# A change to a kernel

A Trainium2 kernel in Tile. Each change is traced through the code before it is run; then its result is given, and at the end why.

## The inputs

From the reference program:

~~~python
D_MODEL = 1024
BATCH = 1
SEQ = 512
DEPTH = 1
CTX_LEN = 256
GRID_W = 64
EPS = 1e-6
N_MOD = 9
D_FF = 2816
GLA_HEADS = 4
GLA_DK = D_MODEL // 8
GLA_DV = D_MODEL // 4
GLA_RANK = 16
GLA_TAU = 16.0
GLA_CHUNK = 64
DIFF_HEADS = 8
DIFF_DH = D_MODEL // 16
Q_BLOCK = 128
ROPE_BASE = 10000.0
GLA_QK = GLA_HEADS * GLA_DK
GLA_V = GLA_HEADS * GLA_DV
DIFF_QK = DIFF_HEADS * 2 * DIFF_DH
DIFF_V = DIFF_HEADS * 2 * DIFF_DH
IN_SPLITS = (GLA_QK, GLA_QK, GLA_V, GLA_V, 2 * GLA_RANK, DIFF_QK, DIFF_QK, DIFF_V, 2 * D_MODEL)
IN_COLS = 2 * GLA_QK + 2 * GLA_V + 2 * GLA_RANK + 2 * DIFF_QK + DIFF_V + 2 * D_MODEL
kernel_name = 'hybrid_gla_diffattn_macaron_dit'
_drawn_inputs = setup_inputs
def setup_inputs(seed: int = 0) -> dict:
    key = jax.random.key(seed)
    ks = jax.random.split(key, 30)
    f32 = jnp.float32
    def nrm(k, shape, scale):
        return jax.random.normal(k, shape, f32) * scale
    def gain(k, shape):
        return 1.0 + 0.02 * jax.random.normal(k, shape, f32)
    L = DEPTH
    return {
        'x': nrm(ks[0], (BATCH, SEQ, D_MODEL), 1.0),
        'c': nrm(ks[1], (BATCH, D_MODEL), 1.0),
        'ctx': nrm(ks[2], (BATCH, CTX_LEN, D_MODEL), 1.0),
        'c_ctx': nrm(ks[3], (D_MODEL,), 1.0),
        'w_ada': nrm(ks[4], (L, D_MODEL, N_MOD * D_MODEL), 0.5 * D_MODEL ** -0.5),
        'b_ada': nrm(ks[5], (L, N_MOD * D_MODEL), 0.02),
        'ffn1_norm': gain(ks[6], (L, D_MODEL)),
        'ffn1_w1': nrm(ks[7], (L, D_MODEL, D_FF), D_MODEL ** -0.5),
        'ffn1_w3': nrm(ks[8], (L, D_MODEL, D_FF), D_MODEL ** -0.5),
        'ffn1_w2': nrm(ks[9], (L, D_FF, D_MODEL), D_FF ** -0.5),
        'mix_norm': gain(ks[10], (L, D_MODEL)),
        'w_in': nrm(ks[11], (L, D_MODEL, IN_COLS), D_MODEL ** -0.5),
        'gla_gate_w2': nrm(ks[12], (L, 2, GLA_RANK, GLA_QK), GLA_RANK ** -0.5),
        'gla_gate_b': nrm(ks[13], (L, 2, GLA_QK), 0.1),
        'gla_out_norm': gain(ks[14], (L, GLA_V)),
        'diff_lambda': nrm(ks[15], (L, 4, DIFF_DH), 0.1),
        'diff_out_norm': gain(ks[16], (L, DIFF_V)),
        'w_branch_gla': nrm(ks[17], (L, GLA_V, D_MODEL), GLA_V ** -0.5),
        'w_branch_diff': nrm(ks[18], (L, DIFF_V, D_MODEL), DIFF_V ** -0.5),
        'w_out': nrm(ks[19], (L, D_MODEL, D_MODEL), D_MODEL ** -0.5),
        'ffn2_norm': gain(ks[20], (L, D_MODEL)),
        'ffn2_w1': nrm(ks[21], (L, D_MODEL, D_FF), D_MODEL ** -0.5),
        'ffn2_w3': nrm(ks[22], (L, D_MODEL, D_FF), D_MODEL ** -0.5),
        'ffn2_w2': nrm(ks[23], (L, D_FF, D_MODEL), D_FF ** -0.5),
        'final_norm': gain(ks[24], (D_MODEL,)),
    }
def setup_inputs(seed=0):
    import zlib
    import numpy as np
    out = dict(_drawn_inputs(seed))
    spreads = {}
    factors = {'ffn1_norm': 8.0,
     'mix_norm': 8.0,
     'gla_gate_w2': 2.75,
     'gla_gate_b': 8.0,
     'gla_out_norm': 25.507,
     'diff_lambda': 4.778,
     'diff_out_norm': 64.0,
     'ffn2_norm': 33.562,
     'final_norm': 8.032}
    for name, (base, spread) in spreads.items():
        noise = np.random.default_rng([zlib.crc32(name.encode()), seed]).standard_normal(out[name].shape)
        drawn = base * np.exp(spread * noise) if base else spread * noise
        out[name] = jnp.asarray(drawn.astype(out[name].dtype))
    for name, factor in factors.items():
        out[name] = (out[name] * factor).astype(out[name].dtype)
    return out
~~~

## The kernel

This version passes the check below. Parts that the changes do not touch are left out, as marked.

~~~python
import math
from contextlib import ExitStack
import numpy as np
import concourse.bass as bass
import concourse.tile as tile
from concourse import mybir
from concourse.masks import make_identity
F32 = mybir.dt.float32
F32R = mybir.dt.float32r
I32 = mybir.dt.int32
U8 = mybir.dt.uint8
AF = mybir.ActivationFunctionType
ALU = mybir.AluOpType
AX = mybir.AxisListType
PSUM = bass.MemoryType.PSUM
DRAM = bass.MemoryType.DRAM
P = 128
D = 1024
KT = D // P
TL = 512
TC = 256
T = TL + TC
# ... lines 23 to 29 stand in the diff
DH = 8
NL = 7
CK = 128
NCK = TL // CK
CW = CK + 1
PW = NCK * CW + TC + 1
C0 = NCK * CW
WPRI = 30
RB, WB = 2, 3
NH = 5
HN = TL // 2
HF = [(0, HN), (HN, HN)]
LAM_INIT = 0.8 - 0.6 * math.exp(-0.3 * 0)
V_BADA = 0
V_FFN1 = 72
V_MIX = 80
V_FFN2 = 88
# ... lines 47 to 50 left out
VW = 128
def layer(tc, a, out, dump=None, stop=None):
    nc = tc.nc
    V, S, G, PE, SY = nc.vector, nc.scalar, nc.gpsimd, nc.tensor, nc.sync
    es = ExitStack()
    def pool(name, bufs=1, **kw):
        return es.enter_context(tc.tile_pool(name=name, bufs=bufs, **kw))
# ... lines 58 to 69 left out
    def u(s):
        uid[0] += 1
        return f"{s}{uid[0]}"
# ... lines 73 to 78 left out
    V.memset(ones, 1.0)
    vec = cst.tile([P, VW], F32, name="vec")
    SY.dma_start(vec, a["vecs"])
    mods = cst.tile([P, 72, 2], F32, name="mods")
    modA = cst.tile([P, 5, KT], F32, name="modA")
    loaded = [None]
    def wload(src, w=1024, eng=None, hold=None):
        pl, n, wt = (*hold, w) if hold else (wp, WB, 1024)
        raw = wp.tile([P, 1024], F32, tag="raw", name=u("raw"), bufs=RB)
        hi = pl.tile([P, wt], F32R, tag="whi", name=u("whi"), bufs=n)
        lo = pl.tile([P, wt], F32R, tag="wlo", name=u("wlo"), bufs=n)
        with tc.high_priority(offset=WPRI):
            SY.dma_start(raw[:, :w], src)
            S.activation(hi[:, :w], raw[:, :w], AF.Copy)
            ld = (eng or V).tensor_tensor(lo[:, :w], raw[:, :w], hi[:, :w].bitcast(F32), op=ALU.subtract)
        loaded[0] = ld.ins
        return hi, lo
# ... lines 96 to 104 stand in the diff
            V.scalar_tensor_tensor(jk, w, 1.0, sc[:, i, :], op0=ALU.mult, op1=ALU.mult,
                                   accum_out=mods[:, j, i:i + 1])
    def ada_bias(m0, m1, which):
        for i in which:
            V.tensor_tensor(mods[:, m0 * 8:m1 * 8, i], mods[:, m0 * 8:m1 * 8, i],
                            vec[:, V_BADA + m0 * 8:V_BADA + m1 * 8], op=ALU.add)
    def mod_scale(dst, gv, m, i):
        V.scalar_tensor_tensor(modA[:, dst, :], mods[:, m * 8:m * 8 + 8, i], 1.0,
                               vec[:, gv:gv + KT], op0=ALU.add, op1=ALU.mult)
    def halves(ap):
        return ap.rearrange("p (t n) -> p t n", t=2)
    def newton(pool_, y, v, shp, tag):
        t = pool_.tile(shp, F32, tag=tag + "t", name=u("nt"))
        V.tensor_scalar(y.bitcast(I32), v.bitcast(I32), 1, None, op0=ALU.logical_shift_right)
        V.tensor_scalar(y.bitcast(I32), y.bitcast(I32), -1, 0x5F3759DF, op0=ALU.mult, op1=ALU.add)
        for _ in range(3):
            V.scalar_tensor_tensor(t, y, -0.5, y, op0=ALU.mult, op1=ALU.mult)
            V.tensor_tensor(t, t, v, op=ALU.mult)
            V.scalar_tensor_tensor(y, t, 1.5, y, op0=ALU.add, op1=ALU.mult)
    class Rms:
        def __init__(self, pool_, n):
            self.p, self.n, self.c = pool_, n, 0
            self.acc = pool_.tile([P, n], F32, tag="acc", name=u("acc"), bufs=2)
# ... lines 128 to 133 left out
        def add(self, ap, eng=V):
            sq = self.square()
            S.activation(sq, ap, AF.Square)
            if 1 < self.c < KT:
                eng.tensor_tensor(self.acc, self.acc, sq, op=ALU.add)
        def add2(self, ap, ap2):
# ... lines 140 to 142 left out
            G.tensor_tensor(halves(sq[:, n:]), ap2, ap2, op=ALU.mult)
# ... lines 144 to 146 left out
        def scale(self, start=None):
            nt = self.n // P
            pv = sm(u("pv"))
            with tc.issue_after(start) if start else ExitStack():
                for t in range(nt):
                    for i, q in enumerate((self.acc, self.sq)):
                        PE.matmul(pv[:, t:t + 1], q[:, t * P:(t + 1) * P], ones[:, 0:1], start=i == 0, stop=i == 1)
            v = self.p.tile([P, nt], F32, tag="rv", name=u("v"), bufs=2)
            y = self.p.tile([P, nt], F32, tag="ry", name=u("y"), bufs=2)
            V.tensor_scalar(v, pv[:, :nt], 1.0 / D, EPS, op0=ALU.mult, op1=ALU.add)
            newton(self.p, y, v, [P, nt], "nw")
            return y
        def finish(self, R, start=None, after=None):
            if not callable(R):
                R = lambda t, R=R: R[:, t * P:(t + 1) * P]
            nt = self.n // P
            y = self.scale(start)
            with tc.issue_after(after()) if after else ExitStack():
                for t in range(nt):
                    dg = self.p.tile([P, P], F32, tag="dg", name=u("dg"), bufs=3)
                    V.tensor_scalar(dg, ident, y[:, t:t + 1], None, op0=ALU.mult)
                    mm = PE.matmul(R(t), ones, dg, start=True, stop=True)
            return mm.ins
    def mod_h(pool_, x_, R, k, m, i, ai, hh, hl):
        n = x_.shape[-1]
        h = pool_.tile([P, n], F32, tag="h", name=u("h"), bufs=2)
        sh = mods[:, m * 8 + k, i:i + 1]
        V.scalar_tensor_tensor(h, x_, modA[:, ai, k:k + 1], R, op0=ALU.mult, op1=ALU.mult)
        S.activation(hh, h, AF.Identity, bias=sh)
        V.scalar_tensor_tensor(hl, h, sh, hh.bitcast(F32), op0=ALU.add, op1=ALU.subtract)
# ... lines 177 to 187 left out
    def mm_k(dst, w, h, k, segs):
        wh, wl = w
        ks = slice(k * P, (k + 1) * P)
        for o0, n in segs:
            PE.matmul(dst(o0, n), wl[:, ks], h.at(0, k, o0, n), start=(k == 0), stop=False)
        for i in (1, 0):
            for o0, n in segs:
                mm = PE.matmul(dst(o0, n), wh[:, ks], h.at(i, k, o0, n), start=False,
                               stop=(k == KT - 1 and i == 0))
        return mm.ins
    class Ffn:
        def __init__(self, w13, w2, h, segs):
            self.w13, self.w2, self.h, self.segs = w13, w2, h, segs
            self.tot = sum(n for _, n in segs)
            self.ring = {}
        def psum(self):
# ... lines 204 to 206 left out
        def up(self, f):
            pts, ds = self.psum()
            for i in range(2):
                w = wload(self.w13[f, i])
# ... lines 211 to 213 left out
        def act(self, f, pts):
            fp, parts = self.fp, [(0, self.tot)] if f < NF - 1 else HF
            s, g = [fp.tile([P, self.tot], F32, tag=t, name=u(t), bufs=2) for t in ("s", "g")]
            gh, gl = [fp.tile([P, self.tot], F32R, tag=t, name=u(t), bufs=8) for t in ("gh", "gl")]
# ... lines 218 to 220 left out
            for o0, n in parts:
                sl = slice(o0, o0 + n)
                self.mark = V.tensor_tensor(g[:, sl], s[:, sl], pts[1][:, sl], op=ALU.mult).ins
                S.activation(gh[:, sl], g[:, sl], AF.Copy)
                V.tensor_tensor(gl[:, sl], g[:, sl], gh[:, sl].bitcast(F32), op=ALU.subtract)
            self.ring[f] = (gh, gl)
        def down_w(self, f0, nf, m, eng=None, hold=None):
            off = f0 * D + m * nf * P
            return wload(self.w2[:, off:off + nf * P], nf * P, eng, hold)
        def down(self, f0, nf, m, parts, w=None):
            wh, wl = w or self.down_w(f0, nf, m)
            for x_, o0, n, gt in parts:
                pt = gm(u("dn"))
                for j in range(nf):
                    ks = slice(j * P, (j + 1) * P)
                    gh, gl = self.ring[f0 + j]
                    mm3(pt[:, :n], wh[:, ks], wl[:, ks], gh[:, o0:o0 + n], gl[:, o0:o0 + n], j == 0, j == nf - 1)
                mm = V.scalar_tensor_tensor(x_, pt[:, :n], gt, x_, op0=ALU.mult, op1=ALU.add)
            return mm.ins
        def run(self, first, parts, extra=None):
            prev = None
            for f0, nf in CHUNKS:
                for j in range(nf):
                    if f0 + j >= first:
                        self.up(f0 + j)
                    mark = self.mark
                    if j == 0 and prev is not None:
                        for m in range(KT):
                            mark = self.down(*prev, m, parts(m))
                    if extra is not None:
                        with tc.issue_after(mark):
# ... lines 252 to 266 stand in the diff
    HT = [(0, TH), (TH, TH)]
    h1 = Parts(B)
    h1.at = lambda i, k, o0, n: B[k // 4 * 2 + o0 // TH][i][:, k % 4, :]
    def psum2():
        t = [big(u("h13")) for _ in range(2)]
        return t, [(lambda o0, n, q=q: q[:, o0 // TH * 512:o0 // TH * 512 + TH]) for q in t]
    with tc.tile_pool(name="st", bufs=1) as sp_:
        scT = sp_.tile([P, KT, 32], F32, name="scT")
        V.memset(scT, 0.0)
        SY.dma_start(scT[:, :, 0:2], a["cT"])
        for k in range(0, KT, 2):
            SY.dma_start(xT[:, k:k + 2], a["x"][:, k:k + 2])
        S.activation(scT[:, :, 0:2], scT[:, :, 0:2], AF.Silu)
        xlat, xctx = xT[:, :, :, :LH], xT[:, :, :, LH:]
        r1 = Rms(sp_, T)
        for k in range(KT):
            r1.add2(xlat[:, k], xctx[:, k])
        pts, ds = psum2()
        ws = []
        R = gm(u("R")), gm(u("R"))
        ars = {}
        def ada_sum(k):
            aw = sp_.tile([P, KT, 256], F32, tag="aw", name=u("aw"), bufs=5)
            SY.dma_start(aw, a["ada01"][k])
            if k == 0:
                ws.extend(wload(w13[0, i], eng=G) for i in range(2))
            pa = sm(u("pa"))
            for kk in range(KT):
                g = 32 * (kk % 4)
                mm = PE.matmul(pa[g:g + 32, :256], scT[:, kk, :], aw[:, kk, :], start=kk < 4, stop=kk >= 4,
                               tile_position=(0, g))
            ars[k] = sp_.tile([P, 256], F32, tag="ar", name=u("ar"), bufs=3)
            S.activation(ars[k], pa[:, :256], AF.Copy)
            return mm.ins
        def ada_mods(k):
            pm = sm(u("pm"))
            for q in range(2):
                PE.transpose(pm[:, q * P:(q + 1) * P], ars[k][:, q * P:(q + 1) * P], ident)
            mt = sp_.tile([P, 2, 2], F32, tag="mt", name=u("mt"), bufs=3)
            V.tensor_reduce(mt, pm[:, :256].rearrange("p (q g i) -> p q i g", q=2, g=4)[:, :, 0:2, :], axis=AX.X,
                            op=ALU.add)
            for q in range(2):
                G.tensor_scalar(mods[:, 8 * q + k, :], mt[:, q, :],
                                vec[:, V_BADA + 8 * q + k:V_BADA + 8 * q + k + 1], None, op0=ALU.add)
            G.tensor_scalar(modA[:, 0:2, k], mods[:, 8 + k, :], 1.0, vec[:, V_FFN1 + k:V_FFN1 + k + 1],
                            op0=ALU.add, op1=ALU.mult)
        def ahead():
            ada_sum(0)
            ada_mods(0)
            return ada_sum(1)
        def tok(k):
            for i, (x_, R_) in enumerate(((xlat[:, k], R[0]), (xctx[:, k], R[1][:, :TC]))):
                V.scalar_tensor_tensor(x_, x_, modA[:, i, k:k + 1], halves(R_), op0=ALU.mult, op1=ALU.mult)
                S.activation(x_, x_, AF.Identity, bias=mods[:, k, i:i + 1])
# ... lines 321 to 332 stand in the diff
            if k + 2 < KT:
                with tc.issue_after(mark):
# ... lines 335 to 341 stand in the diff
        gh, gl = ring[f]
        s, p1, p3 = sums()[:, :T].rearrange("p (t n) -> p t n", t=2), *[q.rearrange("p (t n) -> p t n", t=2)[:, :, :TH] for q in pts]
        S.activation(s, p1, AF.Silu)
        V.tensor_tensor(s, s, p3, op=ALU.mult)
        S.activation(gh, s, AF.Copy)
        V.tensor_tensor(gl, s, gh.bitcast(F32), op=ALU.subtract)
    def sums():
        return sf.tile([P, D], F32, tag="Y", name=u("Y"), bufs=1)
    ring = {}
    def new_g(f):
        ring[f] = tuple(rg.tile([P, 2, TH], F32R, tag=t, name=u(t), bufs=4) for t in ("gh", "gl"))
    new_g(0)
# ... lines 354 to 376 stand in the diff
    adp = ada_es.enter_context(tc.tile_pool(name="adp", bufs=1, side="right"))
    sr = ada_es.enter_context(tc.tile_pool(name="sr", bufs=1, side="right"))
    sc = adp.tile([P, 2, D], F32, name="sc")
    SY.dma_start(sc[:, 0, :], a["c"].to_broadcast([P, D]))
# ... lines 381 to 399 stand in the diff
        return hi, lo
    def ring_w(raw):
        return split_w(raw, *(wp.tile([P, 1024], F32R, tag=t, name=u(t), bufs=WB) for t in ("whi", "wlo")))
    def prep(p, i):
        X = wp.tile([P, 1024], F32, tag="raw", name=u("raw"), bufs=RB)
        L = sf.tile([P, 1024], F32, tag="L", name=u("L"), bufs=1)
        A = sf.tile([P, 512], F32, tag="A", name=u("A"), bufs=1)
        Y = sums()
        l, r = slice(0, 512), slice(512, 1024)
        with tc.high_priority(offset=WPRI):
            SY.dma_start(X[:, l], w13[2 * p, i][:, l])
            SY.dma_start(A, w13[2 * p + 1, i][:, l])
            SY.dma_start(L[:, r], w13[2 * p + 1, i][:, r])
            SY.dma_start(L[:, l], w13[2 * p, i][:, r])
            V.tensor_tensor(X[:, r], A, L[:, r], op=ALU.add)
            V.tensor_tensor(Y[:, l], X[:, l], X[:, r], op=ALU.add)
            V.tensor_tensor(Y[:, r], X[:, l], A, op=ALU.add)
            V.tensor_tensor(A, Y[:, l], L[:, l], op=ALU.add)
            return ring_w(X), ring_w(Y), L, A
    def late(w):
        with tc.high_priority(offset=WPRI):
            return split_w(w[2], spare[1], spare[2]), split_w(w[3], spare[0][:, :512], spare[0][:, 512:])
    def prod(dst, w, c0, op, first):
        for k in range(4):
            ks = slice(c0 + k * P, c0 + (k + 1) * P)
            hi, lo = w[0][:, ks], w[1][:, ks]
            bh, bl = op[0][:, k, :], op[1][:, k, :]
            PE.matmul(dst, lo, bh, start=first and k == 0, stop=False, skip_group_check=True)
            PE.matmul(dst, hi, bl, start=False, stop=False, skip_group_check=True)
            mm = PE.matmul(dst, hi, bh, start=False, stop=k == 3, skip_group_check=True)
        return mm.ins
# ... lines 431 to 437 stand in the diff
        def out(q, c, neg, add=None, psum=None):
            f, h = 2 * p + q // 2, q % 2
            sq = s[:, q, :]
            if i == 0:
                if psum is None:
                    V.tensor_tensor(sq, c, add, op=ALU.add)
                return S.activation(sq, sq if psum is None else psum, AF.Silu, scale=-1.0 if neg else 1.0)
            if psum is None:
                V.tensor_tensor(c, c, add, op=ALU.add)
            src = c if psum is None else psum
            if neg:
# ... lines 449 to 491 stand in the diff
        return wload(w2d[:, off:off + nf * P], nf * P, eng, hold)
    LAT, CTX = (slice(0, LH), TL), (slice(LH, TH), TC)
    def down(f0, nf, w, c0, seg):
        (sl, n), (wh, wl) = seg, w
        pt = gm(u("dn"))
        o_ = halves(pt[:, :n])
# ... lines 498 to 530 stand in the diff
    mod_scale(3, V_MIX, 4, 1)
    mod_scale(4, V_FFN2, 7, 0)
    if dump is not None and "mods" in dump:
        V.memset(mods[:, 40:, 1], 0.0)
    dbg("mods", mods)
    xp = xs1.enter_context(tc.tile_pool(name="xp", bufs=1, side="right"))
    xl = xp.tile([P, KT, TL], F32, name="xl")
    xc = xp.tile([P, KT, TC], F32, name="xc")
    n2_es = ExitStack()
    n2 = n2_es.enter_context(tc.tile_pool(name="n2", bufs=1, side="right"))
    rl, rc = Rms(n2, TL), Rms(n2, TC)
    dnw, held = ffn_es.enter_context(tc.tile_pool(name="dnw", bufs=1)), []
    with tc.high_priority(offset=WPRI):
        for m in range(KT):
            SY.dma_start(halves(xl[:, m, :]), xs[:, m, :, :LH])
# ... lines 546 to 552 stand in the diff
        down_last(w, LAT, xl[:, m, :], gate[:, 0, m:m + 1])
        held += [w] * (m < NH)
        rl.add(xl[:, m, :])
    R2 = big(u("R"))
    rl.finish(R2)
    hx = new_h()
    for m in range(KT):
        w = held[m] if m < NH else down_w(*CHUNKS1[-1], m, G)
        down_last(w, CTX, xc[:, m, :], gate[:, 1, m:m + 1])
        rc.add(xc[:, m, :], G)
        mod_h(n2, xl[:, m, :], R2[:, :TL], m, 3, 0, 2, *[hx.at(q, m, 0, TL) for q in range(2)])
    dbg("x1", xl)
    dbg("c1", xc)
    ffn_es.close()
    if stop == "ffn1":
        n2_es.close()
        xs1.close()
        es.close()
# ... lines 571 to 574 left out
    def gemm_lat(blks, eng=None):
        ws = [wload(a["win"][b], eng=eng) for b in blks]
        pts = [gm(u("pl")) for _ in blks]
# ... lines 578 to 581 left out
    def mgate(pool_, tag, j, eng=None):
        pt, = gemm_lat([49 + j], eng)
        t = pool_.tile([P, TL], F32, tag=tag, name=u("mg"), bufs=2)
        S.activation(t, pt, AF.Tanh, scale=0.5)
        SY.dma_start(mgd[j], t)
    yp_es = ExitStack()
    ydp = yp_es.enter_context(tc.tile_pool(name="ydp", bufs=1))
    yD = ydp.tile([P, DH, TL], F32, tag="y0", name="yD")
    def gemm_fm(blk):
        w = wload(a["win"][blk])
        pl = gm(u("pl"))
        pc = sm(u("pc"))
        for k in range(KT):
            mm_k(lambda o0, n: pl if o0 == 0 else pc[:, :n], w, hx, k, [(0, TL), (TL, TC)])
        return pl, pc
    def tm_items(blk, nt, consume):
        w = []
        def item(t2):
            if not w:
                w.extend(wload(a["win"][blk + i]) for i in range(2))
            pt = gm(u("ptm"))
            for t in (t2, t2 + 1):
                o_ = pt[:, (t - t2) * 256:(t - t2 + 1) * 256]
                for k in range(KT):
                    wh, wl = w[k // 4]
# ... lines 607 to 609 left out
                    PE.matmul(o_, tl, wh[:, cs], start=f, stop=False)
                    PE.matmul(o_, th, wl[:, cs], start=False, stop=False)
                    PE.matmul(o_, th, wh[:, cs], start=False, stop=l)
            consume(t2, pt)
        return [lambda t2=t2: item(t2) for t2 in range(0, nt, 2)]
    def weave(gen, items):
        items = list(items)
        for _ in gen:
            if items:
                items.pop(0)()
# ... lines 620 to 622 left out
    with tc.tile_pool(name="lmp", bufs=1) as lp:
# ... lines 624 to 631 left out
        V.scalar_tensor_tensor(nlam, lam2[:, 1:2], -LAM_INIT, lam2[:, 0:1], op0=ALU.add, op1=ALU.subtract)
    with tc.tile_pool(name="dqp", bufs=1) as dq:
# ... lines 634 to 636 left out
        def rope(src, dst, scale):
# ... lines 638 to 640 left out
            V.scalar_tensor_tensor(t1, src, scale, cs_t[:, 0, :], op0=ALU.mult, op1=ALU.mult)
            V.scalar_tensor_tensor(sw, sw, scale, cs_t[:, 1, :], op0=ALU.mult, op1=ALU.mult)
# ... lines 643 to 645 left out
        def diff_q(pl):
            qh = dq.tile([P, TL], F32R, tag="qh", name=u("qh"), bufs=1)
            QQ = dq.tile([P, 2, 2, TL], F32R, tag="QQ", name=u("QQ"), bufs=3)
            qr = rope(pl, None, 0.125)
            S.activation(qh, qr, AF.Copy)
            V.tensor_tensor(qr, qr, qh.bitcast(F32), op=ALU.subtract)
# ... lines 652 to 657 left out
        def diff_k(blk):
            pl, pc = gemm_fm(blk)
            kr = dp.tile([P, T], F32, tag="kr", name=u("kr"), bufs=1)
            kh = dp.tile([P, T], F32R, tag="kh", name=u("kh"), bufs=1)
            KK = dp.tile([P, 2, T], F32R, tag="KK", name=u("KK"), bufs=3)
            S.activation(kr[:, TL:], pc[:, :TC], AF.Copy)
            rope(pl, kr[:, :TL], 1.0)
            S.activation(kh, kr, AF.Copy)
            V.tensor_tensor(kr, kr, kh.bitcast(F32), op=ALU.subtract)
            for c in range(2):
                r, o_ = slice(c * 64, (c + 1) * 64), slice((1 - c) * 64, (2 - c) * 64)
                SY.dma_start(KK[r, c, :].bitcast(F32), kh[r, :].bitcast(F32))
                SY.dma_start(KK[o_, c, :].bitcast(F32), kr[r, :])
            return KK
        def diff_items(un, st):
            b0 = un * 6
            def fq(hh):
                st[f"q{hh}"] = diff_q(gemm_lat([b0 + hh])[0])
            def fk(hh):
                st[f"k{hh}"] = diff_k(b0 + 2 + hh)
            def fv0():
                st["v"] = tuple(dp.tile([P, 6, 256], F32R, tag=t, name=u(t), bufs=2) for t in ("vh", "vl"))
            def ev(t2, pt):
                vh, vl = st["v"]
                p2 = pt.rearrange("p (a b) -> p a b", a=2)
                S.activation(vh[:, t2:t2 + 2, :], p2, AF.Copy)
                V.tensor_tensor(vl[:, t2:t2 + 2, :], p2, vh[:, t2:t2 + 2, :].bitcast(F32), op=ALU.subtract)
# ... lines 685 to 688 left out
        def attend(un, st):
            vh, vl = st["v"]
            def score(i):
# ... lines 692 to 694 left out
                e = dp.tile([P, 2, T], F32, tag="e", name=u("e"), bufs=2)
                st4 = dp.tile([P, 6], F32, tag="st4", name=u("st4"), bufs=4)
                for c in range(2):
                    sp = big(u("S"))
                    for q in (1, 0):
                        for n0, n1 in ((0, TL), (TL, T)):
                            PE.matmul(sp[:, n0:n1], QQ[:, q, c, qs], KK[:, c, n0:n1], start=q == 1, stop=q == 0)
                    V.reduce_max(st4[:, c:c + 1], sp[:, :T], axis=AX.X, negate=True)
                    S.activation(e[:, c, :], sp[:, :T], AF.Exp, bias=st4[:, c:c + 1],
# ... lines 704 to 706 left out
                S.activation(e[:, 0, :], e[:, 0, :], AF.Copy, scale=st4[:, 4:5])
# ... lines 708 to 711 left out
            def flip(i, e):
# ... lines 713 to 716 left out
                for j in range(6):
                    PE.transpose(tp[:, j * P:(j + 1) * P], e[:, 0, j * P:(j + 1) * P], ident)
                tv = tp[:, :T].rearrange("p (a b) -> p a b", a=6)
                asl = slice((i % 2) * P, (i % 2 + 1) * P)
                S.activation(ah[:, :, asl], tv, AF.Copy)
                V.tensor_tensor(al[:, :, asl], tv, ah[:, :, asl].bitcast(F32), op=ALU.subtract)
            def value(i2):
                ah, al = aT[i2]
                hh, half = i2 // 2, i2 % 2
                op = sm(u("o"))
                es_ = slice(hh * P, (hh + 1) * P)
                for j in range(6):
                    mm3(op[:, :256], vh[:, j, es_], vl[:, j, es_], ah[:, j, :], al[:, j, :], j == 0, j == 5)
                S.activation(yD[:, un * 2 + hh, half * 256:(half + 1) * 256], op[:, :256], AF.Copy)
# ... lines 731 to 743 left out
        df_es = ExitStack()
        st = {}
        for hh, pl in enumerate(gemm_lat([0, 1], G)):
            st[f"q{hh}"] = diff_q(pl)
        mgate(dq, "t1", 0, G)
        mgate(dq, "t1", 1, G)
        Rc = R2[:, TL:T]
# ... lines 751 to 753 left out
        n2_es.close()
        xs1.close()
        dp = df_es.enter_context(tc.tile_pool(name="dfp", bufs=1))
# ... lines 757 to 759 left out
        for un in range(1, 4):
            nst = {}
            weave(attend(un - 1, st), diff_items(un, nst))
            st = nst
        vD = cst.tile([P, DH, 4], F32, name="vD")
        def head_sums(un):
            pv = sm(u("pvd"))
            for hd in (2 * un, 2 * un + 1):
                sq = dq.tile([P, TL], F32, tag="t1", name=u("sqd"), bufs=2)
                S.activation(sq, yD[:, hd, :], AF.Square)
                for t in range(4):
                    c = hd % 2 * 4 + t
                    PE.matmul(pv[:, c:c + 1], sq[:, t * P:(t + 1) * P], ones[:, 0:1], start=True, stop=True)
            V.tensor_scalar(vD[:, 2 * un:2 * un + 2, :], pv[:, :8].rearrange("p (h t) -> p h t", h=2), 1.0 / 128, EPS,
                            op0=ALU.mult, op1=ALU.add)
        its = [lambda j=j: mgate(dq, "t1", j) for j in range(2, 10)]
        for un in range(3):
            its.insert(2 + 2 * un, lambda un=un: (its_mg.pop(0)(), head_sums(un)))
        its_mg = [its.pop(k) for k in (7, 5, 3)]
        weave(attend(3, st), its)
        head_sums(3)
        df_es.close()
    dbg("oD", yD)
    ygp = yp_es.enter_context(tc.tile_pool(name="ygp", bufs=1))
    yG = ygp.tile([P, KT, TL], F32, tag="y1", name="yG")
    gc_es = ExitStack()
    gcp = gc_es.enter_context(tc.tile_pool(name="gcp", bufs=1))
    msk = gcp.tile([P, NL, P], U8, name="msk")
    gG = gcp.tile([P, KT], F32, name="gG")
    V.tensor_scalar(gG, vec[:, V_GLA:V_GLA + KT], 0.5, None, op0=ALU.mult)
# ... lines 790 to 792 left out
    gi = gc_es.enter_context(tc.tile_pool(name="gip", bufs=1))
    bs = {}
    def split(yhl, y):
        for k in range(KT):
            S.activation(yhl[0][:, k, :], y[:, k, :], AF.Copy)
            V.tensor_tensor(yhl[1][:, k, :], y[:, k, :], yhl[0][:, k, :].bitcast(F32), op=ALU.subtract)
    def branch(br, j, th, yhl):
        z = bs["z"][:, j, :]
        SY.dma_start(th, mgd[br * 8 + j])
        w = wload(a["wbr"][br * 8 + j])
# ... lines 803 to 807 left out
        else:
            V.scalar_tensor_tensor(th, th, 1.0, pt, op0=ALU.add, op1=ALU.mult)
            V.tensor_tensor(z, z, th, op=ALU.add)
            S.activation(zh[:, j, :], z, AF.Copy)
            V.tensor_tensor(zl[:, j, :], z, zh[:, j, :].bitcast(F32), op=ALU.subtract)
    lr_es = ExitStack()
    lp = lr_es.enter_context(tc.tile_pool(name="lrp", bufs=1, side="right"))
# ... lines 815 to 819 left out
    mskf, w2f, lrf = scr[:, :NL * P], scr[:, 1024:2048], scr[:, 2048:2048 + T]
    SY.dma_start(mskf, a["msk"].rearrange("p l t -> p (l t)"))
    SY.dma_start(w2f, a["gw2"])
    pl, pc = gemm_fm(48)
# ... lines 824 to 826 left out
    for t in range(4):
        PE.transpose(ry[0:8, t * P:(t + 1) * P], yr[:, :, t], ident)
    rh = gi.tile([P, TL], F32R, tag="y", name="ryh", bufs=1)[0:8, :]
    rl_ = gi.tile([P, T], F32R, tag="k", name="ryl", bufs=2)[0:8, :TL]
    S.activation(rh, ry[0:8, :], AF.Copy)
    V.tensor_tensor(rl_, ry[0:8, :], rh.bitcast(F32), op=ALU.subtract)
    gD = lp.tile([P, DH], F32, name="gD")
    V.tensor_scalar(gD, vec[:, V_DIFF:V_DIFF + DH], 1.0 - LAM_INIT, None, op0=ALU.mult)
    def head_norm(hd):
        R = sm(u("Rd"))
        PE.matmul(R, selb[:, hd, :], rl_, start=True, stop=False)
        PE.matmul(R, selb[:, hd, :], rh, start=False, stop=True)
        V.scalar_tensor_tensor(yD[:, hd, :], yD[:, hd, :], gD[:, hd:hd + 1], R, op0=ALU.mult, op1=ALU.mult)
    w2h = lp.tile([P, 1024], F32R, name="w2h")
    S.activation(w2h, w2f, AF.Copy)
    V.tensor_tensor(w2h[64:128, :], w2f[64:128, :], w2h[64:128, :].bitcast(F32), op=ALU.subtract)
    lrs = lp.tile([P, T], F32R, name="lrs")
    S.activation(lrf[:, :TL], pl, AF.Copy)
    S.activation(lrf[:, TL:], pc[:, :TC], AF.Copy)
    S.activation(lrs, lrf, AF.Copy)
    for q in (1, 3):
        r = slice(q * 32, q * 32 + 32)
        V.tensor_tensor(lrs[r, :], lrf[r, :], lrs[r, :].bitcast(F32), op=ALU.subtract)
    G.tensor_copy(msk, mskf.rearrange("p (l t) -> p l t", l=NL))
    abs_ = {}
    def gate_exp(hd):
        for d in range(2):
            z = big(u("z"))
            wsl = slice(d * 512 + hd * P, d * 512 + (hd + 1) * P)
            PE.matmul(z[:, :TL], w2h[:, wsl], lrs[:, :TL], start=True, stop=True)
            PE.matmul(z[:, TL:T], w2h[:, wsl], lrs[:, TL:], start=True, stop=True)
            gb = vec[:, V_GB + d * 4 + hd:V_GB + d * 4 + hd + 1]
            ab = abs_[hd, d] = lp.tile([P, T], F32, tag="ab", name=u("ab"), bufs=8)
            pd = pres[:, hd, d, :]
            S.activation(ab, z[:, :T], AF.Abs, bias=gb)
            V.tensor_scalar(lat(pd)[:, :, 1:], z[:, :TL].rearrange("p (c t) -> p c t", t=CK), gb, 0.0,
                            op0=ALU.add, op1=ALU.min)
            V.tensor_scalar(pd[:, C0 + 1:], z[:, TL:T], gb, 0.0, op0=ALU.add, op1=ALU.min)
            ge = S.activation(ab, ab, AF.Exp, scale=-1.0).ins
            G.memset(lat(pd)[:, :, 0:1], 0.0)
            G.memset(pd[:, C0:C0 + 1], 0.0)
        return ge
    def gate_sum(hd):
        for d in range(2):
            pd, ab = pres[:, hd, d, :], abs_[hd, d]
            for s0, o0, n in [(c * CK, c * CW + 1, CK) for c in range(NCK)] + [(TL, C0 + 1, TC)]:
                w_ = pd[:, o0:o0 + n]
                V.tensor_tensor_scan(w_, w_, ab[:, s0:s0 + n], 0.0, op0=ALU.add, op1=ALU.subtract)
    def gla_items(hd):
        b0 = 24 + hd * 6
        st = {}
        def fq():
            st["q"] = gi.tile([P, TL], F32, tag="q", name=u("q"), bufs=2)
            S.activation(st["q"], gemm_lat([b0])[0], AF.Copy, scale=float(128 ** -0.5))
        def fk():
            k = st["k"] = gi.tile([P, T], F32, tag="k", name=u("k"), bufs=2)
            pl, pc = gemm_fm(b0 + 1)
            S.activation(k[:, :TL], pl, AF.Copy)
            S.activation(k[:, TL:], pc[:, :TC], AF.Copy)
# ... lines 886 to 889 left out
        def ev(t2, pt):
            S.activation(st["v"][:, t2:t2 + 2, :], pt.rearrange("p (a b) -> p a b", a=2), AF.Copy)
        def eg(t2, pt):
            p2 = pt.rearrange("p (a b) -> p a b", a=2)
            th = gi.tile([P, 2, 256], F32, tag="y", name=u("th"), bufs=1)
            S.activation(th, p2, AF.Tanh, scale=0.5)
            V.scalar_tensor_tensor(st["sg"][:, t2:t2 + 2, :], th, 1.0, p2, op0=ALU.add, op1=ALU.mult)
# ... lines 897 to 908 left out
    with tc.issue_after(ge):
# ... lines 910 to 917 left out
    lr_es.close()
    with tc.tile_pool(name="glp", bufs=1) as gp:
        IT = 1.0 / 16.0
        def gla_core(hd, st, tail):
            q, k, v, sg = (st[n] for n in ('q', 'k', 'v', 'sg'))
            pf, pb = pres[:, hd, 0, :], pres[:, hd, 1, :]
            lf, lb = lat(pf), lat(pb)
# ... lines 925 to 943 left out
            def keys(d):
                order = list(range(NCK)) if d == 0 else list(range(NCK - 1, -1, -1))
# ... lines 946 to 950 left out
            def states(d):
                order = list(range(NCK)) if d == 0 else list(range(NCK - 1, -1, -1))
# ... lines 953 to 1006 left out
            def outs(hf):
# ... lines 1008 to 1010 left out
                ss = gp.tile([P, 2], F32, tag="ss", name=u("ss"), bufs=2)
                vv = gp.tile([P, 2], F32, tag="vv", name=u("vv"), bufs=2)
                rr = gp.tile([P, 2], F32, tag="rr", name=u("rr"), bufs=2)
                for c in range(2):
                    ch = 2 * hf + c
                    o_ = op[:, c, :]
# ... lines 1017 to 1027 left out
            def flips(hf):
# ... lines 1029 to 1035 left out
                for et in range(2):
                    S.activation(yG[:, 2 * hd + et, hs], tp[:, et * 256:(et + 1) * 256], AF.Copy,
                                 scale=gG[:, 2 * hd + et:2 * hd + et + 1])
# ... lines 1039 to 1059 left out
        tail = []
# ... lines 1061 to 1091 left out
    with tc.tile_pool(name="brp", bufs=1, side="right") as bp:
# ... lines 1093 to 1106 left out
    def w_out(h, m):
# ... lines 1108 to 1111 left out
        for k in range(KT):
            mm = mm_k(lambda o_, n_: pt[:, :n_], w, Parts((zh, zl)), k, [(o0, n)])
# ... lines 1114 to 1117 left out
    def norm3(h, start, after):
        o0, n = HF[h]
        R = sm(u("R3"))
# ... lines 1121 to 1124 left out
    def up_half(f, h):
        w, _, ds = up2[f]
        for k in range(KT):
            for i in range(2):
                mm = mm_k(ds[i], w[i], f2.h, k, [HF[h]])
# ... lines 1130 to 1149 left out
    with tc.tile_pool(name="ffn2", bufs=1) as fp:
# ... lines 1151 to 1159 left out
        for o0, n in HF:
# ... lines 1161 to 1168 left out
            if o0:
                tok = [big(u("tok")) for _ in range(n // P)]
                def flip(ks):
                    for k in ks:
                        for t, pt in enumerate(tok):
                            mm = PE.transpose(pt[:, k * P:(k + 1) * P], xg[:, k, o0 + t * P:o0 + (t + 1) * P], ident)
# ... lines 1175 to 1186 left out
            R = sm(u("Rf"))
# ... lines 1188 to 1269 left out
~~~

## The check

Each version is built for the chip and then run in the instruction-level simulator with its race detector on. The run must end, and the outputs must be finite and agree with the reference within bounds. A version can fail by a data race, a semaphore race, a deadlock, NaN or inf, wrong values, a read of memory that it has not written, or a refusal by the build. The simulator fills memory that was never written with NaN and refuses most reads of bytes that still belong to an earlier tile. Tile gives a tile its slot at its first write; tiles of one tag take their slots in the order in which the code first writes them, while other ready work may be reordered; a deadlock over slots is found when the kernel is built.

## Change 1, to the kernel above

~~~diff
--- before.py
+++ after.py
@@ -23,7 +23,7 @@
 FF = 2816
 NF = FF // P
 CHUNKS = [(0, 6), (6, 6), (12, 5), (17, 5)]
-CHUNKS1 = [(f, 2) for f in range(0, 18, 2)] + [(18, 4)]
+CHUNKS1 = [(0, 2)] + [(f, 4) for f in range(2, NF, 4)]
 TH, LH, CH = T // 2, TL // 2, TC // 2
 EPS = 1e-6
 GH = 4
@@ -96,9 +96,9 @@
     def mm3(out_, wh, wl, xh, xlo, first, last):
         PE.matmul(out_, wl, xh, start=first, stop=False)
         PE.matmul(out_, wh, xlo, start=False, stop=False)
-        PE.matmul(out_, wh, xh, start=False, stop=last)
+        return PE.matmul(out_, wh, xh, start=False, stop=last).ins
     def ada_dot(pool_, junk, sc, j, which):
-        w = pool_.tile([P, D], F32, tag="adaw", name=u("adaw"), bufs=2)
+        w = pool_.tile([P, D], F32, tag="adaw", name=u("adaw"), bufs=4)
         SY.dma_start(w, a["ada"][j - 16])
         for i in which:
             jk = junk()
@@ -252,15 +252,16 @@
                             extra(f0 + j)
                 prev = (f0, nf)
     gate = cst.tile([P, 4, KT], F32, name="gate")
-    xs1, th_es, xt_es = ExitStack(), ExitStack(), ExitStack()
-    thp = th_es.enter_context(tc.tile_pool(name="thp", bufs=1, side="right"))
+    xs1, xt_es, ffn_es, sf_es = ExitStack(), ExitStack(), ExitStack(), ExitStack()
+    bp1 = xt_es.enter_context(tc.tile_pool(name="bp1", bufs=1, side="right"))
     xT = xt_es.enter_context(tc.tile_pool(name="xtp", bufs=1, side="right")).tile([P, KT, 2, TH], F32, name="xT")
+    sp0 = ffn_es.enter_context(tc.tile_pool(name="sp0", bufs=1))
     QN = 4 * TH
     homes = [hp.tile([P, KT * TL], F32R, tag=t, name=u(t)) for t in ("hH", "hL", "hC")]
     def quads(t):
         return [t[:, i * QN:(i + 1) * QN].rearrange("p (k n) -> p k n", k=4) for i in range(2)]
     B = {q: quads(t) for q, t in zip((0, 2, 3), homes)}
-    B[1] = [thp.tile([P, 4, TH], F32R, tag="s", name=u("b1"), bufs=2) for _ in range(2)]
+    B[1] = [pl.tile([P, 4, TH], F32R, tag="s", name=u("b1"), bufs=1) for pl in (sp0, bp1)]
     spare = [t[:, 2 * QN:] for t in homes]
     xs = dr.tile([P, KT, 2, TH], F32, name="xs")
     w13 = a["f1w13"]
@@ -321,12 +322,13 @@
             for t in range(2):
                 hh, hl = (h1.at(i, k, t * TH, TH) for i in range(2))
                 S.activation(hh, xT[:, k, t], AF.Copy)
-                V.tensor_tensor(hl, xT[:, k, t], hh.bitcast(F32), op=ALU.subtract)
+                last = V.tensor_tensor(hl, xT[:, k, t], hh.bitcast(F32), op=ALU.subtract)
+            return last.ins
         with tc.issue_after(r1.finish(lambda t: R[t // 4][:, (t % 4) * P:(t % 4 + 1) * P], after=ahead)):
             ada_mods(1)
             mark = ada_sum(2)
         for k in range(KT):
-            tok(k)
+            tdone = tok(k)
             with tc.issue_after(mark):
                 for i in range(2):
                     mark = mm_k(ds[i], ws[i], h1, k, HT)
@@ -335,7 +337,6 @@
                     ada_mods(k + 2)
                     if k + 3 < KT:
                         mark = ada_sum(k + 3)
-    ffn_es, sf_es = ExitStack(), ExitStack()
     rg = ffn_es.enter_context(tc.tile_pool(name="ring", bufs=1))
     sf = sf_es.enter_context(tc.tile_pool(name="sf", bufs=1))
     def act_pair(f, pts):
@@ -354,23 +355,24 @@
     act_pair(0, pts)
     new_g(1)
     pts, ds = psum2()
-    w1s = [wload(w13[1, i], eng=G) for i in range(2)]
+    w1s = [wload(w13[1, i]) for i in range(2)]
     q_ = [xT[:, 4 * (q // 2):4 * (q // 2) + 4, q % 2, :] for q in range(4)]
-    Tq = [[pl.tile([P, 4, TH], F32R, tag=f"T{q}", name=u("T")) for pl in (thp, sf)] for q in range(4)]
+    Tq = [[sf.tile([P, 4, TH], F32R, tag=f"T{q}{i}", name=u("T")) for i in range(2)] for q in range(4)]
     def split_q(i):
         S.activation(Tq[i][0], q_[i], AF.Copy)
         V.tensor_tensor(Tq[i][1], q_[i], Tq[i][0].bitcast(F32), op=ALU.subtract)
     for i in range(2):
         for k in range(KT):
             mark = mm_k(ds[i], w1s[i], h1, k, HT)
-    V.tensor_tensor(q_[0], q_[0], q_[1], op=ALU.subtract)
-    V.tensor_tensor(q_[1], q_[3], q_[1], op=ALU.subtract)
-    V.scalar_tensor_tensor(q_[3], q_[0], -1.0, q_[3], op0=ALU.mult, op1=ALU.subtract)
-    split_q(0)
-    V.scalar_tensor_tensor(q_[2], q_[3], -1.0, q_[2], op0=ALU.mult, op1=ALU.subtract)
-    split_q(3)
-    split_q(1)
-    split_q(2)
+    with tc.issue_after(tdone):
+        V.tensor_tensor(q_[0], q_[0], q_[1], op=ALU.subtract)
+        split_q(0)
+        V.tensor_tensor(q_[1], q_[3], q_[1], op=ALU.subtract)
+        V.scalar_tensor_tensor(q_[3], q_[0], -1.0, q_[3], op0=ALU.mult, op1=ALU.subtract)
+        split_q(3)
+        split_q(1)
+        V.scalar_tensor_tensor(q_[2], q_[3], -1.0, q_[2], op0=ALU.mult, op1=ALU.subtract)
+        split_q(2)
     act_pair(1, pts)
     xt_es.close()
     ada_es = ExitStack()
@@ -381,19 +383,15 @@
     SY.dma_start(sc[:, 1, :], a["c_ctx"].to_broadcast([P, D]))
     S.activation(sc, sc, AF.Silu)
     pairs, ones_ = list(range(16, 40)), list(range(40, 72))
-    def more_ada():
-        if pairs:
-            for j in pairs[:2]:
-                ada_dot(adp, sums, sc, j, (0, 1))
-                if j < 24:
-                    G.tensor_scalar(mods[:, j, :], mods[:, j, :], vec[:, V_BADA + j:V_BADA + j + 1], None,
-                                    op0=ALU.add)
-                    G.tensor_scalar(gate[:, 0:2, j - 16], mods[:, j, :], 0.5, None, op0=ALU.mult)
-            del pairs[:2]
-        else:
-            for j in ones_[:4]:
-                ada_dot(adp, sums, sc, j, (0,))
-            del ones_[:4]
+    def more_ada(n):
+        while n > 0 and (pairs or ones_):
+            both = bool(pairs)
+            j = (pairs or ones_).pop(0)
+            ada_dot(adp, sums, sc, j, (0, 1) if both else (0,))
+            n -= 1 + both
+            if j < 24:
+                G.tensor_scalar(mods[:, j, :], mods[:, j, :], vec[:, V_BADA + j:V_BADA + j + 1], None, op0=ALU.add)
+                G.tensor_scalar(gate[:, 0:2, j - 16], mods[:, j, :], 0.5, None, op0=ALU.mult)
     def split_w(raw, hi, lo):
         S.activation(hi, raw, AF.Copy)
         V.tensor_tensor(lo, raw, hi.bitcast(F32), op=ALU.subtract)
@@ -431,7 +429,11 @@
     ss = {}
     def small(tag):
         return sr.tile([P, TH], F32, tag=tag, name=u(tag), bufs=1)
-    def unit(p, i, w, fills, nxt):
+    order = [mark]
+    def seq(f, *args):
+        with tc.issue_after(order[0]):
+            order[0] = f(*args)
+    def unit(p, i, w, fills, nxt, tail, ada):
         t = big(u("st"))
         pa, pf, pe = t[:, :TH], t[:, 512:512 + TH], sm(u("pe"))[:, :TH]
         X, Y = w[0], w[1]
@@ -449,43 +451,49 @@
                 V.scalar_tensor_tensor(sq, src, -1.0, sq, op0=ALU.mult, op1=ALU.mult)
             else:
                 V.tensor_tensor(sq, sq, src, op=ALU.mult)
+            if f not in ring:
+                new_g(f)
             gh, gl = (g[:, h, :] for g in ring[f])
             S.activation(gh, sq, AF.Copy)
             V.tensor_tensor(gl, sq, gh.bitcast(F32), op=ALU.subtract)
         if i == 0:
-            s = ss[p] = thp.tile([P, 4, TH], F32, tag="s", name=u("s"), bufs=2)
-            new_g(2 * p)
-            new_g(2 * p + 1)
+            ss[p] = sp0.tile([P, 4, TH], F32, tag="s", name=u("s"), bufs=1)
         s = ss[p]
-        L, S4 = late(w)
-        prod(pa, X, 0, B[0], True)
+        seq(prod, pa, X, 0, B[0], True)
         c1 = small("c1")
         S.activation(c1, pa, AF.Copy)
-        prod(pf, X, 512, Tq[0], True)
-        prod(pa, Y, 0, Tq[3], False)
+        seq(prod, pf, X, 512, Tq[0], True)
+        tail()
+        L, S4 = late(w)
+        seq(prod, pa, Y, 0, Tq[3], False)
         c2 = small("c2")
         S.activation(c2, pa, AF.Copy)
-        for f in fills[:len(fills) // 2]:
-            f()
+        def p2():
+            seq(prod, pe, L, 0, B[2], True)
+            out(0, c1, False, pe)
+        def end():
+            seq(prod, pa, L, 512, Tq[2], False)
+            out(2, None, True, psum=pa)
+            seq(prod, pf, S4, 0, B[3], False)
+            out(1, c2, False, pf)
+        now = len(fills) if i else len(fills) // 2
+        for f in fills[:now]:
+            seq(f)
         if not fills:
-            prod(pe, L, 0, B[2], True)
-            out(0, c1, False, pe)
-        prod(pa, Y, 512, Tq[1], False)
+            p2()
+        seq(prod, pa, Y, 512, Tq[1], False)
         c3 = small("c3")
         S.activation(c3, pa, AF.Copy)
-        for f in fills[len(fills) // 2:]:
-            f()
+        for f in fills[now:]:
+            seq(f)
         nw = prep(*nxt) if nxt else None
         out(3, c3, True, pf)
-        more_ada()
-        prod(pa, L, 512, Tq[2], False)
-        out(2, None, True, psum=pa)
-        if fills:
-            prod(pe, L, 0, B[2], True)
-            out(0, c1, False, pe)
-        prod(pf, S4, 0, B[3], False)
-        out(1, c2, False, pf)
-        return nw
+        more_ada(ada)
+        if not fills:
+            return nw, end
+        p2()
+        end()
+        return nw, lambda: None
     w2d = a["f1w2"]
     def down_w(f0, nf, m, eng=None, hold=None):
         off = f0 * D + m * nf * P
@@ -498,33 +506,37 @@
         for j in range(nf):
             ks = slice(c0 + j * P, c0 + (j + 1) * P)
             gh, gl = (g[:, :, sl] for g in ring[f0 + j])
-            mm3(o_, wh[:, ks], wl[:, ks], gh, gl, j == 0, j == nf - 1)
-        return o_
-    def down_add(p, m, wd):
-        if m % 4 == 0:
-            wd[0] = wload(w2d[:, 2 * p * D + m * 256:2 * p * D + (m + 4) * 256])
+            mm = mm3(o_, wh[:, ks], wl[:, ks], gh, gl, j == 0, j == nf - 1)
+        return o_, mm
+    def down_add(c, m, wd):
+        f0, nf = CHUNKS1[c]
+        mw = 8 // nf
+        if m % mw == 0:
+            wd[0] = wload(w2d[:, f0 * D + m * nf * P:f0 * D + (m + mw) * nf * P])
         y = sr.tile([P, 2, TH], F32, tag="yd", name=u("yd"), bufs=2)
         for i, seg in enumerate((LAT, CTX)):
-            S.activation(y[:, :, seg[0]], down(2 * p, 2, wd[0], m % 4 * 256, seg), AF.Copy, scale=gate[:, i, m:m + 1])
+            o_, mm = down(f0, nf, wd[0], m % mw * nf * P, seg)
+            S.activation(y[:, :, seg[0]], o_, AF.Copy, scale=gate[:, i, m:m + 1])
         G.dma_start(xs[:, m], y, accum_op=ALU.add)
+        return mm
     units = [(p, i) for p in range(1, NF // 2) for i in range(2)]
-    w = prep(*units[0])
+    w, tail = prep(*units[0]), lambda: None
     SY.dma_start(xs, a["x"])
     wd = [None]
-    downs = [(p, m) for p in range(NF // 2 - 2) for m in range(KT)]
+    fill = {2 + i: (0, i) for i in range(2)}
+    fill.update({4 * c + i: (c, i) for c in range(1, 5) for i in range(2)})
     for n, un in enumerate(units):
-        if n in (1, 2):
-            more_ada()
-        fills = [lambda d=d: down_add(*d, wd) for d in downs[:(0, 4, 8)[min(n, 2)] if n < 3 else 4]]
-        del downs[:len(fills)]
-        w = unit(*un, w, fills, units[n + 1] if n + 1 < len(units) else None)
-    assert not downs
+        fills = [lambda c=fill[n][0], m=4 * fill[n][1] + j: down_add(c, m, wd) for j in range(4)] if n in fill else []
+        ada = 0 if n == 0 else 4 if n < 4 else 9 if fills else 0
+        if n in (2, 3):
+            more_ada(4)
+        w, tail = unit(*un, w, fills, units[n + 1] if n + 1 < len(units) else None, tail, ada)
+    tail()
     assert not pairs and not ones_
     ada_bias(3, 5, (0, 1))
     ada_bias(5, 9, (0,))
     ada_es.close()
     sf_es.close()
-    th_es.close()
     V.tensor_scalar(gate[:, 2, :], mods[:, 40:48, 0], 0.5, None, op0=ALU.mult)
     V.tensor_scalar(gate[:, 3, :], mods[:, 64:72, 0], 0.5, None, op0=ALU.mult)
     mod_scale(2, V_MIX, 4, 0)
@@ -546,7 +558,7 @@
         for m in range(KT):
             SY.dma_start(halves(xc[:, m, :]), xs[:, m, :, LH:])
     def down_last(w, seg, x_, gt):
-        o_ = down(*CHUNKS1[-1], w, 0, seg)
+        o_, _ = down(*CHUNKS1[-1], w, 0, seg)
         V.scalar_tensor_tensor(halves(x_), o_, gt, halves(x_), op0=ALU.mult, op1=ALU.add)
     for m in range(KT):
         w = down_w(*CHUNKS1[-1], m, hold=(dnw, NH) if m < NH else None)
~~~

### Trace

1. Hunks in order.
   - CHUNKS1 becomes [(0,2),(2,4),(6,4),(10,4),(14,4),(18,4)].
   - `mm3` returns an instruction. `adaw` goes from 2 to 4 slots.
   - `thp` is gone. `B[1]` sits in `sp0` (left, in `ffn_es`) and `bp1` (right, in `xt_es`).
   - `tok` returns its last V instruction. `w1s` is split on V. All eight T tiles now sit in `sf`, and the quadrant sums are reordered under `issue_after(tdone)`.
   - `more_ada(n)` takes a budget.
   - `unit` gets `seq`, lazy `new_g`, a deferred `end`, and a later `late`.
   - `down_add` goes by chunk, and a `fill` table assigns the downs. `th_es.close()` goes.

2. Coverage of chunks. NF = 22, so `range(2, 22, 4)` gives 2, 6, 10, 14, 18. Fills cover c=0 at n=2,3 and c=1..4 at n=4,5, 8,9, 12,13, 16,17, with m = 0..3 at i=0 and 4..7 at i=1. `down_last` takes (18,4). Every f from 0 to 21 is used once. For nf=4, `mw`=2, so the load is 1024 columns and `m % mw * nf * P` is 0 or 512. For nf=2, `mw`=4 and the offsets are 0, 256, 512, 768. The offset `f0 * D + m * nf * P` is the formula that `down_w` already has. The host packing of `f1w2` is among the lines left out; no printed line contradicts it.

3. Do four ring slots hold four-wide chunks? Units are n=2(p-1)+i. f0 and f1 take two slots. n=1 (p=1, i=1) makes f2 and f3, filling the ring. n=3 (p=2, i=1) needs f4 and f5. There `now = len(fills) if i`, so all fills of c=0 (m=4..7) come before `out(3...)`, which calls `new_g(5)`; the slots of f0 and f1 are then free. n=5 runs c=1's last fills (f2..f5) before `new_g(7)` and `new_g(6)`. n=7 makes f8 and f9 in the slots of f4 and f5, already read. n=9 runs c=2 (f6..f9) first, then f11 and f10. n=17 runs c=4 (f14..f17), then f19 and f18; n=19 makes f20 and f21 in the slots of f16 and f17. No allocation waits on later code.

4. Are ring halves complete before a down reads them? n=7 has no fills, so `end` is deferred; it writes f9 half 0 and f8 half 1. At n=8 `tail()` stands before `for f in fills[:now]`, so c=2 reads finished tiles. n=3, 5, 9, 13 and 17 have fills and call `end()` inline. n=19's `end` is run by the `tail()` after the loop, before `down_last`. Closed.

5. What does the deferred `end` read? `pa`, `pf`, `L`, `S4`, `c2` and `s` of its own call, through the closure.
   - `late(w)` overwrites `spare` only after `tail()`.
   - The new `c2 = small("c2")` is written after `tail()`. The new `c1` is written before it, but old `c1` was consumed in `p2` in its own unit; old `c3` by `out(3, c3, True, pf)`.
   - The `s` slot (bufs=1): n=2 binds a new tile, but its first write is in `out(3...)`, after `tail()` finished with the old one. At n=7 `tail()` writes s[2] and s[1] of p=4 before n=7's own deferred `end` reads them at n=8.
   - PSUM: old `t` and new `t` live together. `psum2` already holds two `big` tiles at once, so at least two slots exist; n+2's tile comes after n's release.

6. PSUM accumulation. `pa` starts once with `first=True` and `pf` once at column 512, which is the next 2 KiB bank; `pe` is its own tile. The Trainium skill (PSUM) says a first matmul clears bits over its bank × quadrants. Deferral interleaves another unit's start, but in another tile's bank. `out(3)` reads `pf` before `end` adds S4, as its value needs. Closed.

7. Weight slots: raw 2, whi/wlo 3. At i=0, X and Y are held, fill m=0 takes the third, and the load for m=2 comes after the last X and Y products. At i=1 both loads precede `seq(prod, pa, Y, 512...)`: Y and the first load are held, and X was released after `seq(prod, pf, X, 512, ...)`, so one is free. `prep` then needs two, with Y and the downs finished. `L`, `A` (bufs=1) are rewritten by `prep` after `late` read them. `Y` is rewritten after its split. All slots free in code order, and every `seq` edge points backward in PE code order, so no cycle appears.

8. `seq` values: `prod` returns `mm.ins`, and `down_add` returns the `.ins` that `mm3` gives through `down`; `order = [mark]` starts from a PE matmul. `tdone` is a V instruction, edging V only. `down_last` unpacks the pair. No name is undefined in the printed code.

9. Gate values. Pairs cost 2. n=1 does j=16,17; `more_ada(4)` before n=2 does 18,19, so gates 0..3 exist for m=0..3. n=2 does 20,21 and the call before n=3 does 22,23, giving gates 4..7 for m=4..7. Ten pairs are done after n=3, 15 after n=4, 20 after n=5. n=8 does the last 4 and one single; 31 singles remain, then 22, 13, 4, and 0 at n=16. Both lists are empty at the assert.

10. Quadrant sums. q0=q0-q1; q1=q3-q1; q3=-q0-q3; q2=-q3-q2. The new order keeps this chain; splitting q0 early is safe because q0 is not written again. `B[1]`'s last readers are the f=1 matmuls; the products read only B[0], B[2], B[3] and Tq. So reusing `sp0`'s slot for `s` and closing `bp1` both wait on readers emitted earlier.

11. Pool nesting. Left: sp0, st (closed), ring, sf; `sf_es` closes first, then dnw opens, and `ffn_es` closes dnw, ring, sp0. Right: bp1, xtp close in reverse order before adp and sr open. Both are stacks.

12. Space, bytes per partition. While xT lives: before 36864+24576+34816 = 96256; after 6144+6144+24576+59392 = 96256, equal. Unit phase: homes 49152, wp 32768, ring 24576, sp0 6144, sf 49152+10240 = 59392, adp 8192+16384, sr 4608+6144 = 10752: 207360. Printed constants (ones, taking it as 128 columns, ident, vec, mods, modA, gate, vD) add about 2500: about 209900. The Trainium skill (SBUF) gives ≈208 KiB, 212992. About 3000 remain, with some constants possibly left out; growth is 2048. The later phase with dnw keeps sp0 6144 longer, but sf is gone: about 176 KB.

13. DRAM accumulation: each `G.dma_start(xs[:, m], y, accum_op=ALU.add)` touches a Tile-tracked tile, so repeated m across chunks is ordered, as the skill page on DMA requires. Fewer additions only change rounding.

14. Weighing: no fault was found. The riskiest new access is the deferred `end` reading `spare`, `c2` and `s` inside the next unit; `tail()` standing before `L, S4 = late(w)` closes it. Remaining risks are the unseen packing of `f1w2` and the 3 KB space margin. The forecast is a pass.

Verdict before the run: it passes the check (chance of passing: 83 in 100).

### Result

The version passed the check. It also gave the right result on a Trainium2 chip.

## Why change 1 passed

A near version read memory that it had not written, or went out of bounds:

~~~text
RuntimeError: Attempt to read data for sbuf tensor gate_80 (id: 11) accessed memory that's uninitialized
~~~

From that version to this one:

~~~diff
--- before.py
+++ after.py
@@ -529,5 +529,5 @@
         fills = [lambda c=fill[n][0], m=4 * fill[n][1] + j: down_add(c, m, wd) for j in range(4)] if n in fill else []
         ada = 0 if n == 0 else 4 if n < 4 else 9 if fills else 0
-        if n == 2:
+        if n in (2, 3):
             more_ada(4)
         w, tail = unit(*un, w, fills, units[n + 1] if n + 1 < len(units) else None, tail, ada)
~~~

The tightest point is the gate columns. `down_add` reads `scale=gate[:, i, m:m + 1]`, and `more_ada` writes that column only when it reaches j = 16 + m. A budget of 4 covers two pairs, because `n -= 1 + both` takes 2 for each.

Unit 1 writes columns 0 and 1. The call before unit 2 writes 2 and 3, and unit 2's own call, after its fills, writes 4 and 5. Unit 3 has i = 1, so its fills are m = 4 to 7, and both fill loops, `fills[:now]` and `fills[now:]`, stand before its own `more_ada(ada)`. Columns 6 and 7 therefore have to come from `if n in (2, 3):`, which takes j = 22 and 23 first.

The near version had `if n == 2:`. There unit 3 reached m = 6 with column 6 unwritten in program order, and Tile had no earlier write to order the read after. The message names `gate_80` as uninitialized. It does not name the column, which is likely 6 with i = 0. The asserts did not catch this: with two pairs fewer, the lists still end empty at unit 16.

The rule comes from the code and the message: program order must write a column before it is read.

The trace in hindsight. The forecast was right. Step 9 decided it: it counts gates 4 to 7 as written before m = 4 to 7, and for gates 6 and 7 the near version lacked that. 

Step 14 ranked the deferred `end` as the riskiest access, while the run next door failed at the gate columns. Step 3's ring order and step 12's sum of 207360 bytes recount correctly. The pass settles the `f1w2` packing left open in step 2 and the margin of about 3000 bytes in step 12. Steps 2 and 12 rested partly on left-out lines, and the later-phase total of about 176 KB cannot be formed from the printed ones.

To carry over. When a change moves consumers earlier in a hand-woven schedule or alters a producer's budget per step, tabulate for each step which columns exist before its first read. An assert that the work lists end empty does not check that.
